# A change to a kernel

A Trainium2 kernel in raw Bass. Each change is traced through the code before it is run; then its result is given, and at the end why.

## The inputs

From the reference program:

~~~python
D_MODEL = 2048
BATCH = 1
SEQ = 256
DEPTH = 1
GRID_W = 64
CTX_LEN = 256
EPS = 1e-6
N_BRANCH = 3
N_MOD = 6
N_HEADS = 16
N_KV_HEADS = 4
HEAD_DIM = 128
GROUP = N_HEADS // N_KV_HEADS
ROPE_PAIRS = HEAD_DIM // 4
ROPE_THETA = 10000.0
Q_BLOCK = 128
Q_WIDTH = N_HEADS * HEAD_DIM
KV_WIDTH = N_KV_HEADS * HEAD_DIM
LRU_WIDTH = D_MODEL
LRU_BLOCKS = 16
LRU_BLOCK = LRU_WIDTH // LRU_BLOCKS
LRU_CONV = 4
LRU_C = 8.0
SC_WIDTH = D_MODEL
SC_CONV = 3
PEER_HEADS = 8
PEER_NKEYS = 128
PEER_EXPERTS = PEER_NKEYS * PEER_NKEYS
PEER_QDIM = 256
PEER_TOPK = 16
PEER_BLOCK = 64
IN_SPLITS = (Q_WIDTH, KV_WIDTH, KV_WIDTH, LRU_WIDTH, LRU_WIDTH, SC_WIDTH, SC_WIDTH, SC_WIDTH, N_BRANCH * D_MODEL)
IN_WIDTH = Q_WIDTH + 2 * KV_WIDTH + 2 * LRU_WIDTH + 3 * SC_WIDTH + N_BRANCH * D_MODEL
kernel_name = 'hybrid_dit_gqa_rglru_shortconv_peer'
~~~

The reference program's inputs, by name, type and shape:

~~~text
x: float32 [1, 256, 2048]
c: float32 [1, 2048]
ctx: float32 [1, 256, 2048]
c_ctx: float32 [2048]
w_mod: float32 [1, 2048, 12288]
b_mod: float32 [1, 12288]
norm_mix: float32 [1, 2048]
norm_ffn: float32 [1, 2048]
w_in: float32 [1, 2048, 19456]
q_norm: float32 [1, 128]
k_norm: float32 [1, 128]
lru_conv_w: float32 [1, 4, 2048]
lru_conv_b: float32 [1, 2048]
lru_wa: float32 [1, 2, 16, 128, 128]
lru_ba: float32 [1, 2, 2048]
lru_wx: float32 [1, 2, 16, 128, 128]
lru_bx: float32 [1, 2, 2048]
lru_lambda: float32 [1, 2, 2048]
sc_conv_w: float32 [1, 3, 2048]
sc_conv_b: float32 [1, 2048]
w_o_attn: float32 [1, 2048, 2048]
w_o_lru: float32 [1, 2048, 2048]
w_o_sc: float32 [1, 2048, 2048]
w_out: float32 [1, 2048, 2048]
peer_wq: float32 [1, 2048, 2048]
peer_k1: float32 [1, 8, 128, 128]
peer_k2: float32 [1, 8, 128, 128]
peer_u: float32 [1, 16384, 2048]
peer_v: float32 [1, 16384, 2048]
~~~

## The kernel

This version passes the check below. Parts that the changes do not touch are left out, as marked.

~~~python
import itertools
import numpy as np
import concourse.bass as bass
from concourse import mybir
from contextlib import ExitStack
F32 = mybir.dt.float32
F32R = mybir.dt.float32r
U32 = mybir.dt.uint32
ALU = mybir.AluOpType
ACT = mybir.ActivationFunctionType
AX = mybir.AxisListType
P = 128
D = 2048
KT = D // P
T = 256
# ... lines 16 to 25 left out
PH, NKEYS, TOPK = 8, 128, 16
# ... lines 27 to 29 left out
SPLITS = 4
AHEAD = 5
TINY = 1e-30
LOW = -3.0e38
# ... lines 34 to 55 left out
CCW = P + 2 * T + TOPK
# ... lines 57 to 63 left out
class Steps:
    def __init__(self, sem, names, primed=False):
        self.sem, self.names, self.ahead, self.next = sem, list(names), len(names) if primed else 0, 0
        assert len(set(self.names)) == len(self.names)
    def inc(self, name):
        assert self.names[self.next % len(self.names)] == name, (name, self.names[self.next % len(self.names)])
        self.next += 1
        return self.sem, 1
    def at(self, i, name):
        return self.sem, i * len(self.names) + (self.ahead + self.names.index(name) + 1)
ARENA = 212800
def build(nc, a_stream, a_params, a_consts, a_x, a_ctx, a_gates, a_gains, a_crow, a_wmod, a_bmod, a_gffn, a_keys, a_u, a_v, out):
    ctx = ExitStack()
    with ctx:
        m_dram = nc.dram_tensor("m_rows", [4, D], F32, kind="Internal").ap()
        m_flat = m_dram.rearrange("r (c n) -> (r c) n", n=P)
        def sem(name):
            return ctx.enter_context(nc.semaphore(name))
# ... lines 82 to 97 left out
        R_HC = 65536
# ... lines 99 to 104 left out
        R_E = 180224
# ... lines 106 to 119 left out
        iota = con[:, P + 2 * T:CCW]
# ... lines 121 to 134 left out
        tt_ = sb("tt", o, [P, 2, 2 * T]); o += 4096
# ... lines 136 to 149 left out
        mr = [sb(f"mr{i}", at, [P, D]) for i, at in enumerate((R_E + 8192, R_HC + 16384, R_HC + 24576))]
# ... lines 151 to 205 left out
        rep = sb("rep", o, [P, 2 * NKEYS]); o += 1024
        cand = sb("cand", o, [P, TOPK, TOPK]); o += 1024
        crep = sb("crep", o, [P, TOPK, TOPK]); o += 1024
        oh = sb("oh", o, [P, TOPK, TOPK]); o += 1024
        dg = sb("dg", o, [P, 4, P]); o += 2048
        tv = sb("tv", o, [P, 2, TOPK]); o += 128
        ti = sb("ti", o, [P, 2, TOPK], U32); o += 128
        tif = sb("tif", o, [P, 2, TOPK]); o += 128
        ts_ = sb("ts_", o, [P, TOPK]); o += 64
        tp = sb("tp", o, [P, TOPK], U32); o += 64
        tph = sb("tph", o, [P, 2, TOPK], U32); o += 128
        tpf = sb("tpf", o, [P, 2, TOPK]); o += 128
        te = sb("te", o, [P, 2, TOPK]); o += 128
        tn = sb("tn", o, [P, 8]); o += 32
        assert o <= R_E + 16384 + 3 * WIDE * 4
        o = R_D + 2848
        idx = sb("idx", o, [P, 2, 2, TOPK], U32); o += 256
        gate = sb("gate", o, [P, 2, TOPK]); o += 128
# ... lines 224 to 230 left out
        ps = ctx.enter_context(nc.psum_tensor("ps", [P, 8, 2 * T], F32))
# ... lines 232 to 255 left out
        VM = Steps(sem("dve_mod"), ["b0", "b1", "s0", "s1"])
# ... lines 257 to 280 left out
        VK = Steps(sem("dve_keys"), ["ck", "sk0", "sk1", "cq", "sq0", "sq1", "ss", "rc", "n0", "g0", "n1", "g1"]
                   + [f"{w}{i}" for i in (2, 3) for w in ("n", "c", "s0", "s1", "a")])
# ... lines 283 to 286 left out
        VQ = Steps(sem("dve_peaks"), ["mx", "nm"])
        VP = Steps(sem("dve_norms"), ["rs", "pn"])
        VH_ = Steps(sem("dve_heads"), ["hi", "lo"])
        AS = Steps(sem("act_sc"), ["cg0", "cg1"], primed=True)
        VS = Steps(sem("dve_sc"), [w for i in (0, 1) for w in [f"cu{i}"] + [f"k{k}{b}_{i}" for k in range(SC_TAPS) for b in (0, 1)] + [f"{w}{i}" for w in ("bg", "bh", "bl")]], primed=True)
        VW = Steps(sem("dve_wout"), [f"{w}{c}{t}" for c in (0, 1) for t in (0, 1) for w in ("m", "a")], primed=True)
        VF = Steps(sem("dve_ffn"), ["g1"] + [w for t in (0, 1) for w in (f"ss{t}", f"rc{t}", f"x{t}1", f"hm{t}", f"ha{t}")] + ["acc0"])
        first_half = sem("first_half")
        AF = Steps(sem("act_ffn"), [f"sq{c}{t}" for c in range(NW - 1) for t in (0, 1)] + ["pre"]
                   + [w for t in (0, 1) for w in [f"sq{NW - 1}{t}", f"rt{t}", f"x{t}0"] + [f"h{k}_{t}" for k in range(KT)]])
        PF = Steps(sem("pe_ffn"), [f"t{k}_{t}" for t in (0, 1) for k in range(KT)])
# ... lines 298 to 304 stand in the diff
        top = [f"{w}{s}" for s in (0, 1) for w in ("ma", "ia", "mr", "mb", "ib")]
        VR = Steps(sem("dve_route"), [w + f"_{t}" for t in (0, 1) for w in top + ["cand", "ma2", "ia2", "mr2", "mb2", "ib2",
                   "fi", "nm", "hi", "lo", "fp", "o1", "p1", "e1", "o2", "p2", "e2", "idx", "rg", "gt"]])
        AG = Steps(sem("act_gelu"), ["sg0", "sg1"])
        AE = Steps(sem("act_experts"), [f"dg{t}{k}" for t in (0, 1) for k in range(TOPK)], primed=True)
        VE = Steps(sem("dve_experts"), [w for t in (0, 1) for w in [f"d{t}{k}" for k in range(TOPK)]
                   + [f"{w}{t}" for w in ("g1", "g2", "g3", "g4", "w")]], primed=True)
        VA = Steps(sem("dve_adds"), ["ac0", "ac1"], primed=True)
        PE_ = Steps(sem("pe_experts"), [f"v{t}{k}" for t in (0, 1) for k in range(TOPK)], primed=True)
        VX = Steps(sem("dve_last"), ["m", "o", "m1", "p1"] + [f"{w}{b}" for b in range(4) for w in "xo"])
# ... lines 315 to 323 left out
        PRIMED_P = [PL, PE_]
        block = ctx.enter_context(nc.Block())
        def apart(engine):
            engine.sem_inc(apart_count[engine is nc.gpsimd], 1)
        @block.sync
        def _(sp):
# ... lines 330 to 353 left out
            for h, of in ((4, 0), (6, 4), (7, 6)):
                for s in (0, 1):
                    sp.wait_ge(piece_used, 2 * (WQ0 + 2 * of + s + 1))
# ... lines 357 to 365 left out
        def _(pe):
            for st_ in PRIMED_P:
                pe.sem_inc(st_.sem, st_.ahead)
            mm = nc.tensor.matmul
            def pieces(first, turn, per, p0, n):
                for p in range(p0, p0 + n):
                    pe.wait_ge(lo_done, turn * per + 2 * (first - LRU0) + p + 1)
                    yield (p - p0) * PIECE, wh[p % SPLITS], wl[p % SPLITS]
            def proj(first, turn, p0, outs, moving, per=8, part=range(4)):
                for p in part:
                    (k0, hi, lo), = pieces(first, turn, per, p0 + p, 1)
                    for kk in range(PIECE):
                        k = p * PIECE + kk
                        started = set()
                        for blk in (0, 1):
                            cols = slice(blk * P, (blk + 1) * P)
                            for w, parts in ((hi, (0, 1)), (lo, (0,))):
                                for i, src in enumerate(moving):
                                    bank, c0 = outs(blk, i)
                                    for part_ in parts:
                                        last = mm(ps[:, bank, c0:c0 + T], w[:, kk, cols], src[part_][:, k, :],
                                                  start=(k == 0 and bank not in started), stop=(k == KT - 1), skip_group_check=True)
                                        started.add(bank)
                    last.then_inc(piece_used, 1)
            def proj_both(first, turn, p0, banks, per=8, part=range(4)):
                for p in part:
                    (k0, hi, lo), = pieces(first, turn, per, p0 + p, 1)
# ... lines 393 to 412 left out
            def wide(first, turn, per, p0, bank, src, part=range(8), still=None, free=True):
                for p in part:
                    (k0, hi, lo), = pieces(first, turn, per, p0 + p, 1)
                    hi, lo = (x[:, :, :].rearrange("p (k a) n -> p k (a n)", a=2) for x in (hi, lo))
# ... lines 417 to 446 left out
            def rows_turn(c):
                pe.wait_ge(rows_copied, 2 * (c + 1))
                if c:
                    pe.wait_ge(*VM.at(c - 1, "s0"))
# ... lines 451 to 466 left out
            for k in range(KT):
                if k == 0:
                    pe.wait_ge(*VM.at(1, "s0"))
# ... lines 470 to 508 left out
            def out_turn(n, h0, j, between=None, gated=False):
# ... lines 510 to 516 left out
                elif n == 1:
                    pe.wait_ge(*VH_.at(HEADS - 1, "lo"))
# ... lines 519 to 577 left out
            def values(hd):
                pe.wait_ge(p_stored, 2 * hd + 2)
                if hd:
                    pe.wait_ge(*VH_.at(hd - 1, "lo"))
# ... lines 582 to 611 left out
            with pe.Fori(0, NCH // 2) as i:
                for w in (0, 1):
                    pe.wait_ge(*VS.at(i - 1, f"bg{w}"))
                    for c in range(3):
                        if w == 0 and c == 2:
                            pe.wait_ge(*VO[1].at(NW - 1, "z"))
                        proj(SC0, i, 12 * w + 4 * c, lambda blk, _: (3 * w + c, blk * T), (hx,), per=24)
# ... lines 619 to 644 left out
            def last_piece(p, t, first, last_):
                pe.wait_ge(lo_done, 16 + 2 * (WO0 - LRU0) + p + 1)
                hi, lo = (wh[p % SPLITS], wl[p % SPLITS]) if p < 12 else (eh[p - 12], el[p - 12])
                hi, lo = (x[:, :, :].rearrange("p (k a) n -> p k (a n)", a=2) for x in (hi, lo))
                rows = slice(t * P, (t + 1) * P)
                for kk in (0, 1):
                    k = 2 * (p - 8) + kk
                    mm(ps[:, 2 + t, :], yf[0][:, k, rows], hi[:, kk, :], start=(first and kk == 0), stop=False)
                    mm(ps[:, 2 + t, :], yf[0][:, k, rows], lo[:, kk, :], start=False, stop=False)
                    done = mm(ps[:, 2 + t, :], yf[1][:, k, rows], hi[:, kk, :], start=False, stop=(last_ and kk == 1))
                if t:
                    done.then_inc(piece_used, 1)
                elif last_:
                    done.then_inc(first_half, 1)
            for p in range(8, 16):
                last_piece(p, 0, p == 8, p == 15)
            for p in (12, 8, 9, 10, 11):
                last_piece(p, 1, p == 12, False)
            def turned(k, t):
                if k in (0, KT // 2):
                    pe.wait_ge(*(VF.at(0, f"x{t}1") if k else AF.at(0, f"x{t}0")))
                if t == 0:
                    bank = 4 + k % 4
                    if k >= 4:
                        pe.wait_ge(*AF.at(0, f"h{k - 4}_0"))
                else:
                    bank = (4, 7, 1)[k % 3]
                    pe.wait_ge(*AF.at(0, f"h{k - 3}_1" if k >= 3 else f"h{KT - 1}_0"))
                nc.tensor.transpose(ps[:, bank, t * P:(t + 1) * P], hS[t][:, k * P:(k + 1) * P], ident).then_inc(*PF.inc(f"t{k}_{t}"))
            def first_queries(k, t):
# ... lines 675 to 677 left out
                pe.wait_ge(*AF.at(0, f"h{k}_{t}"))
# ... lines 679 to 688 left out
            def first_scores(t):
                pe.wait_ge(*(AR.at(0, "q") if t else VQ0.at(0, "q0")))
                if t == 0:
                    pe.wait_ge(keys_in, 16)
                for s in (0, 1):
                    last = mm(ps[:, 5 + t, s * NKEYS:(s + 1) * NKEYS], qT[:, 0, s, t * P:(t + 1) * P], keys[:, s, :],
                              start=(s == 0), stop=True, skip_group_check=True)
                last.then_inc(*PR.inc(f"s{t}"))
            for k in range(4):
                turned(k, 0)
            for k in range(KT):
# ... lines 700 to 710 stand in the diff
                first_queries(k, 1)
                if k + 3 < KT:
                    turned(k + 3, 1)
            first_turned(1)
            first_scores(1)
            def route(h):
                for q in (0, 1):
                    if h == 1:
                        w, in_, n = W[2 + q], arrived[2 + q], 16 * (WQ0 // RING + 1)
                    elif h < 4:
                        w, in_, n = WX[2 * h + q - 4], wx_in[2 * h + q - 4], 16
                    elif h == 5:
                        w, in_, n = WA[q], wa_in[q], 16
                    else:
                        w, in_, n = W[q], arrived[q], 16 * (WQ0 // RING + {4: 2, 6: 3, 7: 4}[h])
                    pe.wait_ge(in_, n)
                    if h > 5 and q == 0:
                        pe.wait_ge(*AR.at(h - 2, "q"))
                    for kk in range(HK):
                        k = q * HK + kk
                        for blk in (0, 1):
                            last = mm(ps[:, query_bank(h), blk * T:(blk + 1) * T], w[:, kk, blk * P:(blk + 1) * P], hT[:, k, :],
                                      start=(k == 0 and blk == 0), stop=(k == KT - 1), skip_group_check=True)
                    last.then_inc(piece_used, 2)
            def scores(h):
                pe.wait_ge(*AR.at(h, "q"))
                pe.wait_ge(*VR.at(h - 1, "ib1_1"))
                pe.wait_ge(keys_in, h * 16 + 16)
                for t in (0, 1):
                    for s in (0, 1):
                        last = mm(ps[:, 5 + t, s * NKEYS:(s + 1) * NKEYS], qT[:, h % 3, s, t * P:(t + 1) * P], keys[:, s, :],
                                  start=(s == 0), stop=True, skip_group_check=True)
                    last.then_inc(*PR.inc(f"s{t}"))
            def experts(h, t, scored=None):
                for k in range(TOPK):
# ... lines 746 to 753 left out
                    last.then_inc(*PE_.inc(f"v{t}{k}"))
# ... lines 755 to 768 left out
            route(1)
            route(2)
            scores(1)
            route(3)
            route(4)
            route(5)
            pe.wait_ge(*AR.at(3, "q"))
            for h in range(PH):
                experts(h, 0)
                if 6 <= h + 4 < PH:
                    route(h + 4)
# ... lines 780 to 783 left out
        def _(act):
            for st_ in PRIMED_A:
                act.sem_inc(st_.sem, st_.ahead)
# ... lines 787 to 797 left out
            def tiles(c):
                act.wait_ge(*VM.at(c, "s1"))
                for k in (2 * c, 2 * c + 1):
                    for w, to, at, v in SIDES:
# ... lines 802 to 807 left out
                        fn(to[0][:, k, :], x, ACT.Copy).then_inc(*AH.inc("h" + w))
# ... lines 809 to 834 left out
            def split(first, turn, per, p, slots=None):
                s, q = (p // 2) % RING, p % 2
                act.wait_ge(arrived[s], turn * (per * 2) + 16 * ((first + p // 2) // RING + 1))
# ... lines 838 to 840 left out
                act.wait_ge(piece_used, turn * per + (2 * first + p - SPLITS + 1))
# ... lines 842 to 858 left out
            def pads(j, used):
                act.wait_ge(piece_used, used)
# ... lines 861 to 866 left out
            def lru_turn(j, more):
                def gates(b):
                    for d in (0, 1):
                        for w, name in enumerate(("ba", "bx")):
                            act.wait_ge(*PL.at(j, f"g{b}{d}{'ri'[w]}"))
                            fn(ps[:, 3 + 2 * w + d, :], ps[:, 3 + 2 * w + d, :], ACT.Sigmoid,
                               bias=par[:, bass.ds(j * 2 + (PCOLS[name][0] + d * KT + b), 1)]).then_inc(*AL.inc(f"{'ri'[w]}{d}_{b}"))
                def powers(b):
                    act.wait_ge(*(VL.at(j, "sx0") if b else VL.at(j - 1, "sx1")))
                    act.wait_ge(*AL.at(j, f"i1_{b}"))
                    for d in (0, 1):
                        fn(tt_[:, d, :], ps[:, 3 + d, :], ACT.Tanh, scale=cof[:, 0, bass.ds(j * 2 + (d * KT + b), 1)])\
                            .then_inc(*AL.inc(f"t{d}_{b}"))
                    for d in (0, 1):
                        fn(aa[:, d, :], ps[:, 3 + d, :], ACT.Exp, scale=cof[:, 1, bass.ds(j * 2 + (d * KT + b), 1)])\
                            .then_inc(*AL.inc(f"e{d}_{b}"))
# ... lines 883 to 944 left out
            act.dma_start(srow[:, :], a_crow.to_broadcast([P, D])).then_inc(crow_in, 16)
# ... lines 946 to 952 left out
            for i in (0, 1):
                act.dma_start(gain[:, i, :], a_gains[i:i + 1, :].to_broadcast([P, HD])).then_inc(gains_in, 16)
# ... lines 955 to 995 left out
            for n in range(UNITS + 3):
                if n < UNITS:
                    g, u = divmod(n, 8)
                    hh, qt = divmod(u, 2)
                    act.wait_ge(*VQ.at(n, "nm"))
# ... lines 1001 to 1033 left out
            def beside(j):
# ... lines 1035 to 1037 left out
                if j == 2:
                    act.wait_ge(m_stored, 16)
                    act.dma_start(m2r[:, :], m_dram[0:1, :].to_broadcast([P, D])).then_inc(m2_in, 16)
# ... lines 1041 to 1048 left out
            act.dma_start(m4r[:, :], m_dram[2:3, :].to_broadcast([P, D])).then_inc(rows_in, 16)
            act.dma_start(gfr[:, :], a_gffn.to_broadcast([P, D])).then_inc(rows_in, 16)
# ... lines 1051 to 1053 left out
            act.dma_start(m3r[:, :], m_dram[1:2, :].to_broadcast([P, D])).then_inc(rows_in, 16)
# ... lines 1055 to 1075 left out
            def load_keys(h):
                if h:
                    act.wait_ge(*PR.at(h - 1, "s1"))
                act.dma_start(keys[:, :, :], a_keys[h].rearrange("p (s n) -> p s n", s=2)).then_inc(keys_in, 16)
            def gates(h, t):
                act.wait_ge(*VR.at(h, f"nm_{t}"))
                fn(gate[:, t, :], ts_[:, :], ACT.Exp, bias=tn[:, 0:1], accum_out=tn[:, 1:2]).then_inc(*AX_.inc(f"ex{t}"))
            load_keys(0)
            for t in (0, 1):
# ... lines 1085 to 1089 left out
                for k in range(KT):
                    act.wait_ge(*PF.at(0, f"t{k}_{t}"))
                    fn(hT[:, k, t * P:(t + 1) * P], ps[:, (4, 7, 1)[k % 3] if t else 4 + k % 4, t * P:(t + 1) * P], ACT.Identity,
                       scale=gcol[:, k:k + 1], bias=mcb[:, KT + k:KT + k + 1]).then_inc(*AF.inc(f"h{k}_{t}"))
# ... lines 1094 to 1096 left out
            act.dma_start(m5r[:, :], m_dram[3:4, :].to_broadcast([P, D])).then_inc(last_in, 16)
            def queries(h):
                act.wait_ge(piece_used, 2 * (WQ0 + 2 * h + 2))
                if h >= 3:
                    act.wait_ge(*PR.at(h - 3, "s1"))
# ... lines 1102 to 1105 left out
            def diagonals(h, t, routed=None):
                act.wait_ge(*VE.at(h, f"w{t}"))
                for k in range(TOPK):
                    n = t * TOPK + k
                    act.wait_ge(*(PE_.at(h, "v%d%d" % divmod(n - 4, TOPK)) if n >= 4 else PE_.at(h - 1, f"v1{TOPK - 4 + k}")))
# ... lines 1111 to 1141 left out
        def _(dve):
            for st_ in PRIMED_V:
                dve.sem_inc(st_.sem, st_.ahead)
            tt, tsc, stt = nc.vector.tensor_tensor, nc.vector.tensor_scalar, nc.vector.scalar_tensor_tensor
# ... lines 1146 to 1170 left out
            def mod_cols(c):
                dve.wait_ge(rows_turned, c + 1)
                got = ps[:, 4, 0:8].rearrange("p (b v) -> p b v", v=4)
                shift, scale = mcol[:, 2 * c:2 * c + 2, :], mcol[:, KT + 2 * c:KT + 2 * c + 2, :]
                wide_ = lambda x: x.unsqueeze(2).to_broadcast([P, 2, 2])
# ... lines 1176 to 1202 left out
            nc.vector.reciprocal(lm[3][:, :], lm[3][:, :]).then_inc(*V0_.inc("rz"))
# ... lines 1204 to 1208 left out
            tsc(lm[4][:, :], lm[3][:, :], 1.0 / 17, None, ALU.mult).then_inc(*V0_.inc("q0"))
            for i in range(1, 8):
                dve.wait_ge(*V0_.at(0, f"q{i - 1}"))
                stt(lm[4][:, :], lm[4][:, :], 1.0 / (17 - 2 * i), lm[3][:, :], ALU.add, ALU.mult).then_inc(*V0_.inc(f"q{i}"))
            dve.wait_ge(*V0_.at(0, "q7"))
            stt(lm[4][:, :], lm[4][:, :], 1.0, lm[2][:, :], ALU.add, ALU.mult).then_inc(*V0_.inc("s1"))
            tsc(lm[5][:, :], lm[0][:, :], 0.0, None, ALU.max).then_inc(*V0_.inc("mx"))
            dve.wait_ge(*V0_.at(0, "mx"))
            stt(lm[5][:, :], lm[4][:, :], 2.0, lm[5][:, :], ALU.mult, ALU.add).then_inc(*V0_.inc("sp"))
            dve.wait_ge(*V0_.at(0, "sp"))
            tsc(cof[:, 0, :], lm[5][:, :], 4.0, None, ALU.mult).then_inc(*V0_.inc("c4"))
            tsc(cof[:, 1, :], lm[5][:, :], -8.0, None, ALU.mult).then_inc(*V0_.inc("c8"))
# ... lines 1221 to 1226 left out
            nc.vector.reciprocal(rin0[:, :], rin0[:, :]).then_inc(*V0_.inc("rin"))
            dve.wait_ge(*V0_.at(0, "rin"))
            mod_low(3 * MP)
            for i in (2, 3):
                tsc(xs[:, i, :], xs[:, i, :], rin0[:, i:i + 1], None, ALU.mult).then_inc(*V0_.inc(f"xn{i}"))
# ... lines 1232 to 1265 left out
            def taps(j, b):
# ... lines 1267 to 1270 left out
                for k in range(LRU_TAPS):
                    wk = par[:, bass.ds(j * 2 + (PCOLS["lru_w"][0] + k * KT + b), 1)]
                    if k == 0:
                        tsc(uv, pad[:, b, :, 0:T], wk, par[:, bass.ds(j * 2 + (PCOLS["lru_b"][0] + b), 1)],
                            ALU.mult, ALU.add).then_inc(*VT.inc(f"tap{b}0"))
                    else:
                        dve.wait_ge(*VT.at(j, f"tap{b}{k - 1}"))
                        stt(uv, pad[:, b, :, k:k + T], wk, uv, ALU.mult, ALU.add).then_inc(*VT.inc(f"tap{b}{k}"))
            def driven(j, b):
                dve.wait_ge(*AL.at(j, f"i1_{b}"))
                tt(iu[:, :, :], ps[:, 5:7, :], ub[:, b:b + 1, :].to_broadcast([P, 2, 2 * T]), ALU.mult).then_inc(*VL.inc(f"iu{b}"))
            def decays(j, b):
                dve.wait_ge(*AL.at(j, f"rc{b}"))
                stt(tt_[:, :, :], tt_[:, :, :], 1.0, aa[:, :, :], ALU.add, ALU.mult).then_inc(*VL.inc(f"n1{b}"))
                dve.wait_ge(*VL.at(j, f"n1{b}"))
                stt(aa[:, :, :], tt_[:, :, :], 2.0, aa[:, :, :], ALU.subtract, ALU.mult).then_inc(*VL.inc(f"n2{b}"))
            def gelu_inner(j):
                dve.wait_ge(*AL.at(j, "gq"))
                tsc(gp[:, :], gp[:, :], GELU_A, 1.0, ALU.mult, ALU.add).then_inc(*VL.inc("gp"))
                dve.wait_ge(*VL.at(j, "gp"))
                tt(gp[:, :], gp[:, :], ps[:, 2, :], ALU.mult).then_inc(*VL.inc("gx"))
            def drives(j, b):
                dve.wait_ge(*VL.at(j, f"n2{b}"))
                tsc(tt_[:, :, :], aa[:, :, :], -2.0, -1.0, ALU.mult, ALU.add).then_inc(*VL.inc(f"a{b}"))
# ... lines 1295 to 1297 left out
            def scans(j, b):
                scan = nc.vector.tensor_tensor_scan
                dve.wait_ge(*VL.at(j, f"dr{b}"))
                scan(hf[:, :], tt_[:, 0, :], iu[:, 0, :], 0.0, ALU.mult, ALU.add).then_inc(*VL.inc(f"sf{b}"))
                scan(hb[:, T - 1::-1], tt_[:, 1, T - 1::-1], iu[:, 1, T - 1::-1], 0.0, ALU.mult, ALU.add).then_inc(*VL.inc(f"sc{b}"))
                dve.wait_ge(*VL.at(j, f"sc{b}"))
                scan(hb[:, 2 * T - 1:T - 1:-1], tt_[:, 1, 2 * T - 1:T - 1:-1], iu[:, 1, 2 * T - 1:T - 1:-1], hb[:, 0:1],
                     ALU.mult, ALU.add).then_inc(*VL.inc(f"sx{b}"))
            def lru_out(j, b):
                dve.wait_ge(*VL.at(j, f"sx{b}"))
                tt(hs[:, :], hf[:, T:2 * T], hb[:, T:2 * T], ALU.add).then_inc(*VL.inc(f"hs{b}"))
# ... lines 1309 to 1312 left out
                stt(hs[:, :], hs[:, :], -1.0, gl[:, b * T:(b + 1) * T], ALU.mult, ALU.mult).then_inc(*VL.inc(f"ly{b}"))
# ... lines 1314 to 1378 left out
            def out_turn(n, h0, j, products=(), after=None, ahead=5):
# ... lines 1380 to 1395 left out
                else:
# ... lines 1397 to 1399 left out
                    tt(yv, yv, zt[:, :, :], ALU.add).then_inc(*VO[n].inc("ya"))
# ... lines 1401 to 1408 left out
            def table(to_c, to_s, i, names):
                g_ = gain[:, i, :].rearrange("p (a s j) -> p a s j", a=2, s=2)
                tt(to_c, cosq, gain[:, i:i + 1, :].to_broadcast([P, 2, HD]), ALU.mult).then_inc(*VK.inc(names[0]))
# ... lines 1412 to 1422 left out
            def key_tile(i):
                x = kA[:, i, :]
                tt(heads4(x), heads4(ps[:, i, :]), kri[:, 4 * i:4 * i + 4].unsqueeze(2).to_broadcast([P, 4, HD]), ALU.mult).then_inc(*VK.inc(f"n{i}"))
                dve.wait_ge(*VK.at(0, f"n{i}"))
                if i < 2:
                    tt(heads4(x), heads4(x), gain[:, 1:2, :].to_broadcast([P, 4, HD]), ALU.mult).then_inc(*VK.inc(f"g{i}"))
                else:
                    tt(heads4(kP[:, 0, :]), heads4(x), cosk[:, i - 2:i - 1, :].to_broadcast([P, 4, HD]), ALU.mult).then_inc(*VK.inc(f"c{i}"))
# ... lines 1431 to 1433 left out
                    tt(x, kP[:, 0, :], kP[:, 1, :], ALU.add).then_inc(*VK.inc(f"a{i}"))
# ... lines 1435 to 1441 left out
            nc.vector.reduce_sum(kss[:, :], kQ[:, :, :].rearrange("p t (h d) -> p (t h) d", h=4), AX.X).then_inc(*VK.inc("ss"))
            low(KV0, 0, 0, 12)
            dve.wait_ge(k_rooted, 1)
            nc.vector.reciprocal(kri[:, :], kri[:, :]).then_inc(*VK.inc("rc"))
# ... lines 1446 to 1461 left out
            def q_sums(g):
                if g:
                    dve.wait_ge(q_rooted, g)
                nc.vector.reduce_sum(qss[:, :], qB[:, :, :].rearrange("p t (h d) -> p (t h) d", h=4), AX.X).then_inc(*VN.inc("ss"))
            def rope_sin(g, t):
# ... lines 1467 to 1470 left out
                tt(qA[:, t, :], qA[:, t, :], qB[:, t, :], ALU.add).then_inc(*VN.inc(f"a{t}"))
            def q_scale(g):
                dve.wait_ge(q_rooted, g + 1)
                nc.vector.reciprocal(qri[:, g % 2, :], qri[:, g % 2, :]).then_inc(*VN.inc("rc"))
                dve.wait_ge(*VN.at(g, "rc"))
                tsc(qri[:, g % 2, :], qri[:, g % 2, :], SCALE, None, ALU.mult).then_inc(*VN.inc("sc"))
# ... lines 1477 to 1487 left out
            for n in range(UNITS + 4):
                if n < UNITS:
# ... lines 1490 to 1493 left out
                    nc.vector.reduce_max(peak[:, at], ps[:, 4 + n % 2, :], AX.X).then_inc(*VQ.inc("mx"))
                    dve.wait_ge(*VQ.at(n, "mx"))
                    dve.wait_ge(*VN.at(g, "sc"))
                    tsc(bias_[:, at], peak[:, at], qri[:, g % 2, 4 * qt + hh:4 * qt + hh + 1], -1.0, ALU.mult, ALU.mult).then_inc(*VQ.inc("nm"))
                if 1 <= n < UNITS + 1:
# ... lines 1499 to 1501 left out
                    nc.vector.reciprocal(pinv[:, at], psum_[:, at]).then_inc(*VP.inc("rs"))
                    dve.wait_ge(*VP.at(m, "rs"))
                    tsc(pr[:, m % 3, :], pr[:, m % 3, :], pinv[:, at], None, ALU.mult).then_inc(*VP.inc("pn"))
# ... lines 1505 to 1509 left out
                if n >= 5 and n % 2:
                    hd = (n - 5) // 2
                    dve.wait_ge(heads_done, hd + 1)
                    nc.vector.tensor_copy(br[0][:, hd, :], ps[:, 7, 0:T]).then_inc(*VH_.inc("hi"))
                    dve.wait_ge(*VH_.at(hd, "hi"))
                    tt(br[1][:, hd, :], ps[:, 7, 0:T], br[0][:, hd, :].bitcast(F32), ALU.subtract).then_inc(*VH_.inc("lo"))
# ... lines 1516 to 1530 left out
            for i in range(NCH // 2):
                for w in (0, 1):
# ... lines 1533 to 1542 left out
                    for k in range(SC_TAPS):
                        if k:
                            dve.wait_ge(*VS.at(i, f"k{k - 1}1_{w}"))
                        for b in (0, 1):
                            wk = par[:, bass.ds(i * 4 + (PCOLS["sc_w"][0] + k * KT + 2 * w + b), 1)]
                            if k == 0:
                                tsc(cv[:, b, :], cu[:, b, 0:T], wk, par[:, bass.ds(i * 4 + (PCOLS["sc_b"][0] + 2 * w + b), 1)],
                                    ALU.mult, ALU.add).then_inc(*VS.inc(f"k0{b}_{w}"))
                            else:
                                stt(cv[:, b, :], cu[:, b, k:k + T], wk, cv[:, b, :], ALU.mult, ALU.add).then_inc(*VS.inc(f"k{k}{b}_{w}"))
# ... lines 1553 to 1564 left out
            def beside(j):
                if j == 1:
                    dve.wait_ge(brow_in, 16)
                    dve.wait_ge(*PT.at(0, "t"))
                    tt(mrows[0:MT, :], ps[0:MT, 6, 0:P], brow[0:MT, :], ALU.add).then_inc(*VB.inc("b"))
                    dve.wait_ge(products_done, MT)
                    tt(mcb[:, :], mcols[:, :], pc("b_rest", 0, MT), ALU.add).then_inc(*VB.inc("c"))
                    dve.wait_ge(*VB.at(0, "c"))
                    stt(gcol[:, :], mcb[:, 2 * KT:3 * KT], 1.0, pc("norm_ffn", 0, KT), ALU.add, ALU.mult).then_inc(*VB.inc("g"))
# ... lines 1574 to 1581 left out
            def residual(i, c, t):
                cols_ = slice(i * 1024 + c * WIDE, i * 1024 + (c + 1) * WIDE)
# ... lines 1584 to 1586 left out
                tt(x2[:, t, cols_], x2[:, t, cols_], xm[:, :], ALU.add).then_inc(*VW.inc(f"a{c}{t}"))
            for i, c, ps_ in ((0, 0, range(7, 12)), (0, 1, range(12, 20)), (1, 0, range(5, 16))):
# ... lines 1589 to 1596 left out
                if i == 0 and c == 1:
                    low(WO0, i, 16, 20)
                    dve.wait_ge(rows_in, 48)
                    stt(gfr[:, :], m4r[:, :], 1.0, gfr[:, :], ALU.add, ALU.mult).then_inc(*VF.inc("g1"))
            def mean(t):
                dve.wait_ge(*AF.at(0, f"sq{NW - 1}{t}"))
                nc.vector.reduce_sum(fst[:, t:t + 1], fsq[:, t, :], AX.X).then_inc(*VF.inc(f"ss{t}"))
            def scaled(t):
                dve.wait_ge(*AF.at(0, f"rt{t}"))
                nc.vector.reciprocal(fst[:, 4 + t:5 + t], fst[:, 2 + t:3 + t]).then_inc(*VF.inc(f"rc{t}"))
                dve.wait_ge(*VF.at(0, f"rc{t}"))
                tsc(hS[t][:, D // 2:D], x2[:, t, D // 2:D], fst[:, 4 + t:5 + t], None, ALU.mult).then_inc(*VF.inc(f"x{t}1"))
            def normed(t):
                dve.wait_ge(*AF.at(0, f"x{t}0"))
                dve.wait_ge(*VF.at(0, f"x{t}1"))
                tt(hN[t][:, :], hS[t][:, :], gfr[:, :], ALU.mult).then_inc(*VF.inc(f"hm{t}"))
                dve.wait_ge(*VF.at(0, f"hm{t}"))
                tt(hN[t][:, :], hN[t][:, :], m3r[:, :], ALU.add).then_inc(*VF.inc(f"ha{t}"))
            dve.wait_ge(first_half, 1)
            residual(1, 1, 0)
            mean(0)
            scaled(0)
            dve.wait_ge(piece_used, 2 * WQ0 - 7)
            normed(0)
            dve.wait_ge(*PQ.at(0, "a0"))
# ... lines 1622 to 1695 stand in the diff
                    n = t * TOPK + k
                    dve.wait_ge(u_in[n % NU], h * (2 * TOPK // NU * 16) + 16 * (n // NU + 1))
                    stt(U[n % NU][:, :], U[n % NU][:, :], 1.0, hN[t][:, :], ALU.mult, ALU.mult, accum_out=dot[:, t, k:k + 1])\
                        .then_inc(*VE.inc(f"d{t}{k}"))
                    if added is not None and k == 0:
                        add(*added)
                    elif k >= 1:
                        next(routed, None)
                dve.wait_ge(*VE.at(h, f"d{t}{TOPK - 1}"))
                tt(gs[:, :], dot[:, t, :], dot[:, t, :], ALU.mult).then_inc(*VE.inc(f"g1{t}"))
                dve.wait_ge(*VE.at(h, f"g1{t}"))
                tsc(gs[:, :], gs[:, :], GELU_A, 1.0, ALU.mult, ALU.add).then_inc(*VE.inc(f"g2{t}"))
                dve.wait_ge(*VE.at(h, f"g2{t}"))
                tt(gs[:, :], gs[:, :], dot[:, t, :], ALU.mult).then_inc(*VE.inc(f"g3{t}"))
                dve.wait_ge(*AG.at(h, f"sg{t}"))
                tt(gw[:, :], gw[:, :], dot[:, t, :], ALU.mult).then_inc(*VE.inc(f"g4{t}"))
                dve.wait_ge(*VE.at(h, f"g4{t}"))
                dve.wait_ge(*AE.at(h - 1, f"dg{t}{TOPK - 1}"))
                tt(wt[:, t, :], gw[:, :], gate[:, t, :], ALU.mult).then_inc(*VE.inc(f"w{t}"))
            def add(h, t, first=False):
                dve.wait_ge(*PE_.at(h, f"v{t}{TOPK - 1}"))
                rows = ps[:, 0:4, :].rearrange("p b n -> p (b n)")
                if first:
                    nc.vector.tensor_copy(acc[:, t, :], rows).then_inc(*VA.inc(f"ac{t}"))
                else:
                    tt(acc[:, t, :], acc[:, t, :], rows, ALU.add).then_inc(*VA.inc(f"ac{t}"))
            def turn(h, odd, used=True):
                dots(h, 1, route(h + 1, 0, 1 - odd, used), (h - 1, 1))
                dots(h + 1, 0, route(h + 1, 1, 1 - odd, used), (h, 0))
            def last_row(k):
                j, n = ON_DVE.index(k), TOPK + k
                dve.wait_ge(v_in[n % NV], (PH - 1) * (2 * TOPK // NV * 16) + 16 * (n // NV + 1))
# ... lines 1728 to 1745 stand in the diff
            dots(1, 0, route(1, 1, 1, False), (0, 0, True))
            for h in range(1, PH - 1):
                turn(h, h % 2)
            dots(PH - 1, 1, added=(PH - 2, 1))
            dve.wait_ge(*VE.at(PH - 1, "w1"))
            last_row(1)
            add(PH - 1, 0)
            dve.wait_ge(last_in, 16)
            dve.wait_ge(*VA.at(PH - 1, "ac0"))
# ... lines 1755 to 1757 left out
            tt(acc[:, 0, :], acc[:, 0, :], x2[:, 0, :], ALU.add).then_inc(*VX.inc("o"))
# ... lines 1759 to 1763 left out
            tt(acc[:, 1, :], acc[:, 1, :], x2[:, 1, :], ALU.add).then_inc(*VX.inc("p1"))
            for b in range(4):
                cols_ = slice(b * WIDE, (b + 1) * WIDE)
# ... lines 1767 to 1769 left out
                tt(acc[:, 1, cols_], acc[:, 1, cols_], U[0][:, cols_], ALU.add).then_inc(*VX.inc(f"o{b}"))
        @block.gpsimd
        def _(pool):
            pool.wait_ge(*VH_.at(HEADS - 1, "lo"))
            for n in range(MT):
                if n >= NM:
                    pool.wait_ge(products_done, n - NM + 1)
                pool.dma_start(mr[n % NM][:, :], a_wmod[n]).then_inc(mr_in[n % NM], 16)
            def rows_u(h, odd, t, k, first=False):
                n = t * TOPK + k
                if first and k == 0:
                    pool.wait_ge(*VI.at(0, "idx"))
                    pool.wait_ge(*PF.at(0, f"t{KT - 1}_0"))
                    pool.wait_ge(*VF.at(0, "hm0"))
                elif first and k == 1:
                    pool.wait_ge(piece_used, 2 * WQ0)
                elif first and k == 3:
                    pool.wait_ge(*VF.at(0, "hm1"))
                elif k == (8 if first else 0):
                    pool.wait_ge(*VR.at(h, f"idx_{t}"))
                pool.wait_ge(*(VE.at(h, "d%d%d" % divmod(n - NU, TOPK)) if n >= NU else VE.at(h - 1, f"d1{TOPK - NU + k}")))
                apart(pool)
                nc.gpsimd.indirect_dma_start(out=U[n % NU][:, :], out_offset=None, in_=a_u,
                                             in_offset=bass.IndirectOffsetOnAxis(ap=idx[:, odd, t, k:k + 1], axis=0)).then_inc(u_in[n % NU], 16)
            def rows_v(h, odd, t, k, last=False):
# ... lines 1795 to 1797 left out
                else:
                    pool.wait_ge(*(PE_.at(h, "v%d%d" % divmod(n - NV, TOPK)) if n >= NV else PE_.at(h - 1, f"v1{TOPK - NV + k}")))
                apart(pool)
                nc.gpsimd.indirect_dma_start(out=V[n % NV][:, :], out_offset=None, in_=a_v,
                                             in_offset=bass.IndirectOffsetOnAxis(ap=idx[:, odd, t, k:k + 1], axis=0)).then_inc(v_in[n % NV], 16)
            def turn(h, odd, more=True):
                for k in range(TOPK):
                    rows_u(h, odd, 1, k)
                    rows_v(h, odd, 0, k)
                for k in range(TOPK):
                    if more:
                        rows_u(h + 1, 1 - odd, 0, k)
                    rows_v(h, odd, 1, k, not more)
            for k in range(TOPK):
                rows_u(0, 0, 0, k, True)
                if k == 2:
                    pool.wait_ge(*VF.at(0, "ss1"))
                    rows_v(0, 0, 0, 0)
                if k == 6:
                    pool.wait_ge(*VF.at(0, "ha1"))
                    rows_v(0, 0, 0, 1)
                if k in (9, 12):
                    pool.wait_ge(piece_used, 2 * (WQ0 + 4))
# ... lines 1821 to 1829 stand in the diff
            for k in range(TOPK):
                rows_u(1, 1, 0, k)
                rows_v(0, 0, 1, k)
            for h in range(1, PH - 1):
                turn(h, h % 2)
            turn(PH - 1, 1, more=False)
def kernel(**inputs):
    import concourse.bacc as bacc
    from concourse.bass_utils import run_bass_kernel_spmd as run
# ... lines 1839 to 1852 left out
    out_of = lambda gate, w: np.concatenate([wides(a["w_in"][0][:, gate * CW // 2:gate * CW // 2 + D]), wides(w[0])], axis=1).reshape(-1, P, HK * CW)
# ... lines 1854 to 1867 left out
    keys = np.stack([a["peer_k1"][0], a["peer_k2"][0]], axis=1).transpose(0, 3, 1, 2).reshape(PH, P, 2 * NKEYS)
# ... lines 1869 to 1891 left out
~~~

## The check

Each version is built for the chip and then run in the instruction-level simulator with its race detector on. The run must end, and the outputs must be finite and agree with the reference within bounds. A version can fail by a data race, a semaphore race, a deadlock, NaN or inf, wrong values, a read of memory that it has not written, or a refusal by the build. The simulator fills memory that was never written with NaN and refuses most reads of bytes that still belong to an earlier tile.

## Change 1, to the kernel above

~~~diff
--- before.py
+++ after.py
@@ -298,7 +298,7 @@
         PQ = Steps(sem("pe_first"), ["a0", "b0", "b1"])
         VQ0 = Steps(sem("dve_first"), ["r0", "q0"])
         AQ0 = Steps(sem("act_first"), ["r1"])
-        VI = Steps(sem("dve_indices"), ["fi", "hi", "lo", "fp", "o1", "p1", "e1", "o2", "p2", "e2", "idx"])
+        VI = Steps(sem("dve_indices"), ["ma0", "ia0", "mr0", "ma1", "ia1", "mr1", "cand", "ma2", "ia2", "mr2", "fi", "hi", "lo", "fp", "o1", "p1", "e1", "o2", "p2", "e2", "idx"])
         PR = Steps(sem("pe_route"), ["s0", "s1"])
         AR = Steps(sem("act_queries"), ["q"])
         AX_ = Steps(sem("act_gates"), ["ex0", "ex1"])
@@ -700,11 +700,10 @@
                 first_queries(k, 0)
                 if k + 4 < KT:
                     turned(k + 4, 0)
-            last_piece(13, 1, False, False)
             first_turned(0)
-            last_piece(14, 1, False, False)
             first_scores(0)
-            last_piece(15, 1, False, True)
+            for p in (13, 14, 15):
+                last_piece(p, 1, False, p == 15)
             for k in range(3):
                 turned(k, 1)
             for k in range(KT):
@@ -1622,74 +1621,107 @@
             nc.vector.tensor_copy(dg[:, 0:2, :], ps[:, 0, 0:CW].rearrange("p (s n) -> p s n", s=2)).then_inc(*VQ0.inc("r0"))
             dve.wait_ge(*PQ.at(0, "b0"))
             nc.vector.tensor_copy(qT[:, 0, :, 0:P], ps[:, 2, 0:CW].rearrange("p (s n) -> p s n", s=2)).then_inc(*VQ0.inc("q0"))
-            def route(h, t, odd, used=True, early=False):
+            flat = lambda x: x[:, :, :].rearrange("p a b -> p (a b)")
+            crep8 = [flat(crep)[:, 64 * i:64 * i + 64] for i in (0, 1)]
+            def first8(src, copy, vals, inds, steps, h, ma, ia, mr_):
+                apart(dve)
+                nc.vector.max(vals[:, 0:8], src).then_inc(*steps.inc(ma))
+                dve.wait_ge(*steps.at(h, ma))
+                apart(dve)
+                nc.vector.max_index(inds[:, 0:8], vals[:, 0:8], src).then_inc(*steps.inc(ia))
+                nc.vector.match_replace(copy, vals[:, 0:8], src, LOW).then_inc(*steps.inc(mr_))
+            def next8(copy, vals, inds, h, mr_, mb, ib):
+                dve.wait_ge(*VR.at(h, mr_))
+                apart(dve)
+                nc.vector.max(vals[:, 8:16], copy).then_inc(*VR.inc(mb))
+                dve.wait_ge(*VR.at(h, mb))
+                apart(dve)
+                nc.vector.max_index(inds[:, 8:16], vals[:, 8:16], copy).then_inc(*VR.inc(ib))
+            def pair_sums(to, h, n, wide_):
+                sq_ = [P, wide_, wide_]
+                return tt(to, tv[:, 0, 0:wide_].unsqueeze(2).to_broadcast(sq_), tv[:, 1, 0:wide_].unsqueeze(1).to_broadcast(sq_), ALU.add)
+            def indices(h, t, odd, used, c, shift, at, inc, ready):
+                dve.wait_ge(*ready)
+                nw, of = c.stop - c.start, 1 << shift
+                tsc(tph[:, 0, c], tp[:, c], shift, None, ALU.logical_shift_right).then_inc(*inc("hi"))
+                tsc(tph[:, 1, c], tp[:, c], of - 1, None, ALU.bitwise_and).then_inc(*inc("lo"))
+                dve.wait_ge(*at("lo"))
+                nc.vector.tensor_copy(tpf[:, :, c], tph[:, :, c]).then_inc(*inc("fp"))
+                dve.wait_ge(*at("fp"))
+                for s in (0, 1):
+                    tt(oh[:, c, 0:of], tpf[:, s, c].unsqueeze(2).to_broadcast([P, nw, of]), iota[:, 0:of].unsqueeze(1).to_broadcast([P, nw, of]), ALU.is_equal)\
+                        .then_inc(*inc(f"o{s + 1}"))
+                    dve.wait_ge(*at(f"o{s + 1}"))
+                    tt(oh[:, c, 0:of], oh[:, c, 0:of], tif[:, s, 0:of].unsqueeze(1).to_broadcast([P, nw, of]), ALU.mult).then_inc(*inc(f"p{s + 1}"))
+                    dve.wait_ge(*at(f"p{s + 1}"))
+                    nc.vector.reduce_sum(te[:, s, c], oh[:, c, 0:of], AX.X).then_inc(*inc(f"e{s + 1}"))
+                    dve.wait_ge(*at(f"e{s + 1}"))
+                    if s == 0:
+                        yield
+                if used:
+                    dve.wait_ge(*PE_.at(h - 2, f"v{t}{TOPK - 1}"))
+                stt(idx[:, odd, t, c], te[:, 0, c], float(NKEYS), te[:, 1, c], ALU.mult, ALU.add).then_inc(*inc("idx"))
+            def gated(h, t):
+                dve.wait_ge(*AX_.at(h, f"ex{t}"))
+                nc.vector.reciprocal(tn[:, 2:3], tn[:, 1:2]).then_inc(*VR.inc(f"rg_{t}"))
+                dve.wait_ge(*VR.at(h, f"rg_{t}"))
+                tsc(gate[:, t, :], gate[:, t, :], tn[:, 2:3], None, ALU.mult).then_inc(*VR.inc(f"gt_{t}"))
+            def route(h, t, odd, used=True):
                 n = lambda x: x + f"_{t}"
                 dve.wait_ge(*PR.at(h, f"s{t}"))
-                def first8(src, copy, vals, inds, ma, ia, mr_):
-                    apart(dve)
-                    nc.vector.max(vals[:, 0:8], src).then_inc(*VR.inc(n(ma)))
-                    dve.wait_ge(*VR.at(h, n(ma)))
-                    apart(dve)
-                    nc.vector.max_index(inds[:, 0:8], vals[:, 0:8], src).then_inc(*VR.inc(n(ia)))
-                    nc.vector.match_replace(copy, vals[:, 0:8], src, LOW).then_inc(*VR.inc(n(mr_)))
-                def next8(copy, vals, inds, mr_, mb, ib):
-                    dve.wait_ge(*VR.at(h, n(mr_)))
-                    apart(dve)
-                    nc.vector.max(vals[:, 8:16], copy).then_inc(*VR.inc(n(mb)))
-                    dve.wait_ge(*VR.at(h, n(mb)))
-                    apart(dve)
-                    nc.vector.max_index(inds[:, 8:16], vals[:, 8:16], copy).then_inc(*VR.inc(n(ib)))
                 for s in (0, 1):
                     part = slice(s * NKEYS, (s + 1) * NKEYS)
-                    first8(ps[:, 5 + t, part], rep[:, part], tv[:, s, :], ti[:, s, :], f"ma{s}", f"ia{s}", f"mr{s}")
+                    first8(ps[:, 5 + t, part], rep[:, part], tv[:, s, :], ti[:, s, :], VR, h, n(f"ma{s}"), n(f"ia{s}"), n(f"mr{s}"))
                     yield
-                    next8(rep[:, part], tv[:, s, :], ti[:, s, :], f"mr{s}", f"mb{s}", f"ib{s}")
+                    next8(rep[:, part], tv[:, s, :], ti[:, s, :], h, n(f"mr{s}"), n(f"mb{s}"), n(f"ib{s}"))
                     yield
                 dve.wait_ge(*VR.at(h, n("ib1")))
-                sq_ = [P, TOPK, TOPK]
-                tt(cand[:, :, :], tv[:, 0, :].unsqueeze(2).to_broadcast(sq_), tv[:, 1, :].unsqueeze(1).to_broadcast(sq_), ALU.add)\
-                    .then_inc(*VR.inc(n("cand")))
+                pair_sums(cand[:, :, :], h, n, TOPK).then_inc(*VR.inc(n("cand")))
                 yield
                 dve.wait_ge(*VR.at(h, n("cand")))
-                flat = lambda x: x[:, :, :].rearrange("p a b -> p (a b)")
-                first8(flat(cand), flat(crep), ts_, tp, "ma2", "ia2", "mr2")
+                first8(flat(cand), flat(crep), ts_, tp, VR, h, n("ma2"), n("ia2"), n("mr2"))
                 yield
-                def indices(c, at, inc, ready):
-                    dve.wait_ge(*ready)
-                    nw = c.stop - c.start
-                    tsc(tph[:, 0, c], tp[:, c], 4, None, ALU.logical_shift_right).then_inc(*inc("hi"))
-                    tsc(tph[:, 1, c], tp[:, c], TOPK - 1, None, ALU.bitwise_and).then_inc(*inc("lo"))
-                    dve.wait_ge(*at("lo"))
-                    nc.vector.tensor_copy(tpf[:, :, c], tph[:, :, c]).then_inc(*inc("fp"))
-                    dve.wait_ge(*at("fp"))
-                    for s in (0, 1):
-                        tt(oh[:, c, :], tpf[:, s, c].unsqueeze(2).to_broadcast([P, nw, TOPK]), iota.unsqueeze(1).to_broadcast([P, nw, TOPK]), ALU.is_equal)\
-                            .then_inc(*inc(f"o{s + 1}"))
-                        dve.wait_ge(*at(f"o{s + 1}"))
-                        tt(oh[:, c, :], oh[:, c, :], tif[:, s, :].unsqueeze(1).to_broadcast([P, nw, TOPK]), ALU.mult).then_inc(*inc(f"p{s + 1}"))
-                        dve.wait_ge(*at(f"p{s + 1}"))
-                        nc.vector.reduce_sum(te[:, s, c], oh[:, c, :], AX.X).then_inc(*inc(f"e{s + 1}"))
-                        dve.wait_ge(*at(f"e{s + 1}"))
-                        if s == 0:
-                            yield
-                    if used:
-                        dve.wait_ge(*PE_.at(h - 2, f"v{t}{TOPK - 1}"))
-                    stt(idx[:, odd, t, c], te[:, 0, c], float(NKEYS), te[:, 1, c], ALU.mult, ALU.add).then_inc(*inc("idx"))
-                if early:
-                    nc.vector.tensor_copy(tif[:, :, :], ti[:, :, :]).then_inc(*VI.inc("fi"))
-                    dve.wait_ge(*VI.at(0, "fi"))
-                    yield from indices(slice(0, 8), lambda w: VI.at(0, w), VI.inc, VR.at(h, n("ia2")))
-                    yield
-                next8(flat(crep), ts_, tp, "mr2", "mb2", "ib2")
+                next8(flat(crep), ts_, tp, h, n("mr2"), n("mb2"), n("ib2"))
                 nc.vector.tensor_copy(tif[:, :, :], ti[:, :, :]).then_inc(*VR.inc(n("fi")))
                 tsc(tn[:, 0:1], ts_[:, 0:1], -1.0, None, ALU.mult).then_inc(*VR.inc(n("nm")))
                 yield
-                yield from indices(slice(8 if early else 0, TOPK), lambda w: VR.at(h, n(w)), lambda w: VR.inc(n(w)), VR.at(h, n("ib2")))
+                yield from indices(h, t, odd, used, slice(0, TOPK), 4, lambda w: VR.at(h, n(w)), lambda w: VR.inc(n(w)), VR.at(h, n("ib2")))
                 yield
-                dve.wait_ge(*AX_.at(h, f"ex{t}"))
-                nc.vector.reciprocal(tn[:, 2:3], tn[:, 1:2]).then_inc(*VR.inc(n("rg")))
-                dve.wait_ge(*VR.at(h, n("rg")))
-                tsc(gate[:, t, :], gate[:, t, :], tn[:, 2:3], None, ALU.mult).then_inc(*VR.inc(n("gt")))
+                gated(h, t)
+            def first_eight():
+                dve.wait_ge(*PR.at(0, "s0"))
+                for s in (0, 1):
+                    part = slice(s * NKEYS, (s + 1) * NKEYS)
+                    first8(ps[:, 5, part], rep[:, part], tv[:, s, :], ti[:, s, :], VI, 0, f"ma{s}", f"ia{s}", f"mr{s}")
+                dve.wait_ge(*VI.at(0, "mr1"))
+                pair_sums(crep8[0].rearrange("p (a b) -> p a b", a=8), 0, None, 8).then_inc(*VI.inc("cand"))
+                dve.wait_ge(*VI.at(0, "cand"))
+                first8(crep8[0], crep8[1], ts_, tp, VI, 0, "ma2", "ia2", "mr2")
+                nc.vector.tensor_copy(tif[:, :, 0:8], ti[:, :, 0:8]).then_inc(*VI.inc("fi"))
+                dve.wait_ge(*VI.at(0, "fi"))
+                for _ in indices(0, 0, 0, False, slice(0, 8), 3, lambda w: VI.at(0, w), VI.inc, VI.at(0, "ia2")):
+                    pass
+            def next_eight():
+                n = lambda x: x + "_0"
+                for s in (0, 1):
+                    part = slice(s * NKEYS, (s + 1) * NKEYS)
+                    for w in ("ma", "ia", "mr"):
+                        dve.sem_inc(*VR.inc(n(f"{w}{s}")))
+                    next8(rep[:, part], tv[:, s, :], ti[:, s, :], 0, n(f"mr{s}"), n(f"mb{s}"), n(f"ib{s}"))
+                    yield
+                dve.wait_ge(*VR.at(0, n("ib1")))
+                pair_sums(cand[:, :, :], 0, n, TOPK).then_inc(*VR.inc(n("cand")))
+                for w in ("ma2", "ia2"):
+                    dve.sem_inc(*VR.inc(n(w)))
+                dve.wait_ge(*VR.at(0, n("cand")))
+                nc.vector.tensor_copy(cand[:, 0:8, 0:8], crep8[1].rearrange("p (a b) -> p a b", a=8)).then_inc(*VR.inc(n("mr2")))
+                next8(flat(cand), ts_, tp, 0, n("mr2"), n("mb2"), n("ib2"))
+                nc.vector.tensor_copy(tif[:, :, :], ti[:, :, :]).then_inc(*VR.inc(n("fi")))
+                tsc(tn[:, 0:1], ts_[:, 0:1], -1.0, None, ALU.mult).then_inc(*VR.inc(n("nm")))
+                yield
+                yield from indices(0, 0, 0, False, slice(8, TOPK), 4, lambda w: VR.at(0, n(w)), lambda w: VR.inc(n(w)), VR.at(0, n("ib2")))
+                yield
+                gated(0, 0)
             def dots(h, t, routed=(), added=None):
                 routed = iter(routed)
                 for k in range(TOPK):
@@ -1728,18 +1760,17 @@
                 if j:
                     dve.wait_ge(last_dve, j)
                 stt(acc[:, 1, :], V[n % NV][:, :], wt[:, 1, k:k + 1], acc[:, 1, :], ALU.mult, ALU.add).then_inc(last_dve, 1)
-            first = route(0, 0, 0, False, True)
-            for _ in range(8):
-                next(first)
+            first_eight()
             dve.wait_ge(piece_used, 2 * WQ0)
             residual(1, 1, 1)
-            next(first)
+            rest = next_eight()
+            next(rest)
             mean(1)
-            next(first)
+            next(rest)
             scaled(1)
-            next(first)
+            next(rest)
             normed(1)
-            dots(0, 0, itertools.chain(first, route(0, 1, 0, False)))
+            dots(0, 0, itertools.chain(rest, route(0, 1, 0, False)))
             dots(0, 1, route(1, 0, 1, False))
             dve.wait_ge(piece_used, 2 * (WQ0 + 12))
             nc.vector.memset(acc[:, 1, :], 0.0).then_inc(*VF.inc("acc0"))
@@ -1821,9 +1852,9 @@
                     rows_v(0, 0, 0, k // 3 - 1)
             for k in range(TOPK):
                 rows_u(0, 0, 1, k)
-                if k == 0:
+                if k == 1:
                     pool.wait_ge(piece_used, 2 * (WQ0 + 8))
-                if k in (0, 2, 4, 6):
+                if k in (1, 3, 5, 7):
                     rows_v(0, 0, 0, 4 + k // 2)
                 if k >= NV:
                     rows_v(0, 0, 0, k)
~~~

### Trace

1. The hunks, in order.
- `VI` grows from 11 to 21 names.
- PE: `last_piece` 13, 14 and 15 (bank 3, `piece_used`) now follow `first_turned(0)` and `first_scores(0)`.
- DVE: `route` loses its `early` arm. `first8`, `next8`, `pair_sums`, `indices` and `gated` are hoisted. `first_eight` and `next_eight` are new; they use, among others, bank 5, `rep`, `tv`, `ti`, two parts of `crep` of 64, `cand`, `ts_`, `tp`, `tif`, `tph`, `tpf`, `oh`, `te`, `idx`, and the semaphores of `VI` and `VR`.
- DVE driver: `first_eight()` runs to its end, then `rest = next_eight()` is stepped around `residual`, `mean`, `scaled` and `normed`.
- Pool: a wait and four `rows_v` calls move from even to odd `k`.

2. PE move. Can anything before `first_scores(0)` need pieces 13 to 15? Pieces 12, 8, 9, 10, 11 give five increments. With 2·WQ0 reached after 15, the count stands at 2·WQ0-3 before 13. `normed(0)` waits for 2·WQ0-7, already met by piece 12. `first_scores(0)` waits for `VQ0` "q0", which follows `PQ` a0 and b0 on DVE, with no larger `piece_used` wait in the printed lines. `first_eight` waits only for `PR` s0. `dve.wait_ge(piece_used, 2 * WQ0)` still follows it. No cycle appears.

3. Does the first gather lose an ordering? `rows_u(0,0,0,0,True)` waits for `VI` idx, `PF` t15_0 and hm0. Earlier, s0 implied pieces 13 and 14 were read; now it does not. `k == 1` still waits `2 * WQ0`. The address of `U[0]` against `eh`/`el` is in lines left out, so nothing is charged to it.

4. `VI` increments: two rounds of ma, ia, mr, then cand, ma2, ia2, mr2, fi, hi, lo, fp, o1, p1, e1, o2, p2, e2, idx. That is 6+4+11 = 21, and it matches the list. The wait for "mr1" is count 6, which orders both `rep` halves and `tv`. The wait for "cand" (7) precedes the max over `crep8[0]`. The wait for "fi" (11) comes after mr2 (10), so `crep8[1]` is complete before any later reader.

5. Is an 8x8 block enough for the top eight sums? A pair at ranks (i, j), from 0, is dominated by (i+1)(j+1)-1 others, so a top-eight pair has (i+1)(j+1) ≤ 8 and both ranks at most 7. Shift 3 and mask 7 decode a 64-wide index. `oh[:, 0:8, 0:8]`, `iota[:, 0:8]` and `tif[:, s, 0:8]` agree in shape, and `tif[:, :, 0:8]` has been written. `tv`/`ti` 8:16 are not read until `next_eight` writes them. Values hold.

6. `next_eight`, values. `cand` gets all 16x16 sums, then its 8x8 corner is replaced by `crep8[1]`, where the eight taken entries are LOW. The next max gives ranks 9 to 16 with 16-wide indices, and shift 4 on columns 8:16 fits. `ts_[:, 0:8]` stays from `first_eight`. Sound, if the writes land in order.

7. `VR` counts for `_0`: ma0 1, ia0 2, mr0 3, mb0 4, ib0 5, ma1 6, ia1 7, mr1 8, mb1 9, ib1 10, cand 11, ma2 12, ia2 13, mr2 14, mb2 15, ib2 16. The assertion order in `inc` is kept throughout.

8. The new `dve.sem_inc(*VR.inc(...))` carries no engine work. The Trainium skill's PSUM page calls semaphore ops sequencer-only instructions: the sequencer waits for earlier work to be dispatched, not completed. So these increments may land while an earlier DVE instruction is in flight. Trip s=0: three increments give 3; the wait for mr0 (3) passes properly, since `rep` was ordered through `VI`. The wait for mb0 (4) needs the max. Trip s=1: ib0 may be in flight at 4, and the three increments give 7; the wait for mr1 is 8, so ib0 is needed. Then mb1 is 9 and ib1 is 10. All of these thresholds need every prior increment.

9. The third use differs:
`pair_sums(cand...).then_inc(*VR.inc(n("cand")))`
`for w in ("ma2", "ia2"): dve.sem_inc(*VR.inc(n(w)))`
`dve.wait_ge(*VR.at(0, n("cand")))`
The value is 10 after the ib1 wait. The add is issued; its completion should make 11. The two sequencer increments come before the wait and can make 12 with the add unfinished. The wait is for 11. Can it pass without the add? Yes: 12 ≥ 11, so the wait may be met by ma2 and ia2 rather than by cand.

10. What follows is `tensor_copy(cand[:, 0:8, 0:8], crep8[1]...)`, which writes 64 elements the add also writes. Does another line order them? The next wait is mr2 = 14, after the copy is issued. Nothing between the add and the copy waits for anything else. The Vector page says the pipeline drain between DVE ops is not a data-visibility fence. So the completion increment of cand is not ordered with the wait named for it, and a write-after-write pair on `cand` hangs on it.

11. Remaining DVE places. `next8` on `flat(cand)` waits for 14, which needs everything up to the copy. `tif` is rewritten after e2 of `VI` was awaited. `te[:, s, 8:16]` and `idx` columns 8:16 are disjoint from the first eight. `gates(0,0)` waits for nm_0. Yields: `rest` has 5, of which 3 are consumed; the 2 left plus 9 of `route(0, 1)` and its closing step need 12 of the 15 steps in `dots(0, 0)`. The idx_0 needed by `rows_u` at k=8 is issued by the k=2 step.

12. Pool: `k in (1, 3, 5, 7)` gives `4 + k // 2` = 4, 5, 6, 7, the same rows as 0, 2, 4, 6 gave. The wait precedes them at k=1. No row is lost or doubled.

13. Weighing. Values, shapes, counts and progress hold. The one fault is step 9: threshold 11 is reachable by the two bare increments placed ahead of the wait. It is met at the wait itself, before the copy's overlapping write, so an unordered increment is the likelier first report, with a data race on `cand` second. A pass would need bare increments to retire in order behind the engine's work, which the pages deny. The forecast is a semaphore race.

Verdict before the run: it fails with a semaphore race (chance of passing: 22 in 100).

### Result

The version failed with a data race.

~~~text
RaceCondition: Single-core race (core 0)
WRITE(cand_180) without proper synchronization with prior op WRITE(cand_180) which is DVE instruction #1349, but this WRITE is only synchronized with DVE instructions through #1347.
Prior Instruction I-12349 : DVE TensorTensor wait:S[dve_route]>=10 out=[dt.float32@cand_180_set:[[256, 128], [1, 256]]] in=[dt.float32@tv_184_set:[[32, 128], [1, 16], [0, 16]], dt.float32@tv_184_set+16:[[32, 128], [0, 16], [1, 16]]] op=AluOpType.add  update:S[dve_route]++1
Current Instruction I-12353 : DVE TensorCopy wait:S[dve_route]>=11 out=[dt.float32@cand_180_set:[[256, 128], [16, 8], [1, 8]]] in=[dt.float32@crep_181_set+64:[[256, 128], [1, 64]]]  update:S[dve_route]++1
~~~

## Trying a fix

Steps 9 and 10 found it: #1349, the `cand` add issued at `dve_route` 10, should supply 11, but bare `ma2` and `ia2` increments can satisfy I-12353's wait for 11 first. The wait must precede those increments.

~~~diff
--- before.py
+++ after.py
@@ -1712,7 +1712,7 @@
                 dve.wait_ge(*VR.at(0, n("ib1")))
                 pair_sums(cand[:, :, :], 0, n, TOPK).then_inc(*VR.inc(n("cand")))
+                dve.wait_ge(*VR.at(0, n("cand")))
                 for w in ("ma2", "ia2"):
                     dve.sem_inc(*VR.inc(n(w)))
-                dve.wait_ge(*VR.at(0, n("cand")))
                 nc.vector.tensor_copy(cand[:, 0:8, 0:8], crep8[1].rearrange("p (a b) -> p a b", a=8)).then_inc(*VR.inc(n("mr2")))
                 next8(flat(cand), ts_, tp, 0, n("mr2"), n("mb2"), n("ib2"))
~~~

At 10, only the add can supply 11, so both increments and the overlapping copy follow its completion. They then give 12, 13 and 14 in the asserted order, and later thresholds are unchanged. The bare increments in the `s` loop are safe: the waits for 3 and 8 need every increment issued before them. The remaining risk is a fault hidden behind this one, likeliest the first gather's address or PE order after the moved pieces. Chance of passing: 82 in 100.

The patched version passed the check.

The pass confirms the cause: with the wait first, the add alone can bring the count from 10 to 11. The patch cures the fault, adds no order beyond that wait and keeps the whole change. The bare increments in the `s` loop pass as they stand, so no other place needs mending. The forecast's remark on the gather's address rests on left-out lines. The PE and Pool hunks were not run alone, and the patched version was not run on a chip.

## Why change 1 failed

The deciding rule comes from the Trainium skill's PSUM page: a semaphore increment that the sequencer performs alone, with neither a wait for the earlier engine work nor a drain ahead of it, does not signal that this work has completed. Before the change, every `VR` increment in `route` was attached to an engine instruction, and the wait for `cand` stood before `first8` issued the next ones.

On a chip the order is equally unproved. Yet the Vector page measures stale reads after writes, not write over write on one engine, and the following max waits for 14, so harm is unclear.

The trace in hindsight. Steps 9 and 10 reached the exact pair and the arithmetic. Step 13 went wrong: "so an unordered increment is the likelier first report, with a data race on `cand` second". It assumed, without grounds, that the checker would object to the wait before looking at memory, though step 10 had already set down an overlapping write with nothing between to order it.

The recounts that decide hold: 21 names in `VI`, cand at 11, mr2 at 14, 5 yields with 3 consumed, and 12 of 15 steps. Step 8 is right that the thresholds 3, 8, 9 and 10 need every earlier increment. The run showed no second fault.

To carry over. When bare semaphore increments stand in for removed instructions on DVE, check whether any sits between a DVE instruction and DVE's own wait for its count: if the wait can be met without that instruction, and nothing else orders the two, treat DVE's next overlapping access, where either of the two writes, as a data race.
